# A change to a kernel

A Trainium2 kernel in Tile. Each change is traced through the code before it is run; then its result is given, and at the end why.

## The inputs

From the reference program:

~~~python
D_MODEL = 1024
BATCH = 1
SEQ = 2048
DEPTH = 1
D_MIX = D_MODEL
D_A = D_MIX // 2
D_B = D_MIX - D_A
CHUNK = 128
H_A = 4
HD_A = D_A // H_A
H_B = 4
HD_B = D_B // H_B
CONV_W = 31
D_FF = 4 * D_MODEL
IN_COLS = 2 * D_A + 2 * D_B
EPS = 1e-6
kernel_name = "hybrid_sgu_conformer_conv_block"
_drawn_inputs = setup_inputs
def setup_inputs(seed: int = 0) -> dict:
    key = jax.random.key(seed)
    ks = jax.random.split(key, 20)
    f32 = jnp.float32
    nrm = lambda k, shape, scale: jax.random.normal(k, shape, f32) * scale
    return {
        "x": jax.random.normal(ks[0], (BATCH, SEQ, D_MODEL), f32),
        "norm1_g": 1.0 + nrm(ks[1], (DEPTH, D_MODEL), 0.05),
        "w_in": nrm(ks[2], (DEPTH, D_MODEL, IN_COLS), D_MODEL ** -0.5),
        "sgu_ln_g": 1.0 + nrm(ks[3], (DEPTH, D_A), 0.05),
        "sgu_ln_b": nrm(ks[4], (DEPTH, D_A), 0.02),
        "sgu_w": nrm(ks[5], (DEPTH, H_A, CHUNK, CHUNK), CHUNK ** -0.5),
        "sgu_b": 1.0 + nrm(ks[6], (DEPTH, H_A, CHUNK), 0.1),
        "conv_w": nrm(ks[7], (DEPTH, CONV_W, D_B), CONV_W ** -0.5),
        "conv_b": nrm(ks[8], (DEPTH, D_B), 0.02),
        "conv_ln_g": 1.0 + nrm(ks[9], (DEPTH, D_B), 0.05),
        "conv_ln_b": nrm(ks[10], (DEPTH, D_B), 0.02),
        "w_out": nrm(ks[11], (DEPTH, D_MIX, D_MODEL), D_MIX ** -0.5),
        "norm2_g": 1.0 + nrm(ks[12], (DEPTH, D_MODEL), 0.05),
        "w_ff1": nrm(ks[13], (DEPTH, D_MODEL, D_FF), D_MODEL ** -0.5),
        "w_ff2": nrm(ks[14], (DEPTH, D_FF, D_MODEL), D_FF ** -0.5),
        "final_g": 1.0 + nrm(ks[15], (D_MODEL,), 0.05),
    }
def setup_inputs(seed=0):
    import zlib
    import numpy as np
    out = dict(_drawn_inputs(seed))
    spreads = {}
    factors = {'sgu_ln_g': 4.247,
     'sgu_ln_b': 24.792,
     'conv_b': 4.045,
     'conv_ln_b': 7.055,
     'conv_ln_g': 3.636,
     'sgu_b': 2.922}
    for name, (base, spread) in spreads.items():
        noise = np.random.default_rng([zlib.crc32(name.encode()), seed]).standard_normal(out[name].shape)
        drawn = base * np.exp(spread * noise) if base else spread * noise
        out[name] = __import__('jax').numpy.asarray(drawn.astype(out[name].dtype))
    for name, factor in factors.items():
        out[name] = (out[name] * factor).astype(out[name].dtype)
    return out
~~~

## The kernel

This version passes the check below. Parts that the changes do not touch are left out, as marked.

~~~python
from contextlib import ExitStack
from itertools import chain
import concourse.bass as bass
import concourse.tile as tile
from concourse import mybir
from concourse.masks import make_identity
from concourse._compat import with_exitstack
F32 = mybir.dt.float32
F32R = mybir.dt.float32r
BF16 = mybir.dt.bfloat16
AF = mybir.ActivationFunctionType
ALU = mybir.AluOpType
P = 128
D = 1024
S = 2048
NB = 4
TB = 512
KD = D // P
# ... lines 19 to 21 left out
EPS = 1e-6
V_G1, V_G2, V_LNG, V_LNB, V_CB, V_CG, V_CBE = 0, 8, 16, 20, 24, 28, 32
V_FG = 36
V_CW = 44
NV = V_CW + 4 * TAPS
SLOTS = 42
G_SLOTS = 7
# ... lines 29 to 37 stand in the diff
class Clocked:
    def __init__(self, engine, cost, clock=None):
        self.engine, self.cost, self.clock = engine, cost, clock or Clock()
    @property
    def time(self):
        return self.clock.time
    @time.setter
    def time(self, t):
        self.clock.time = t
# ... lines 47 to 56 left out
def hybrid_block_kernel(
# ... lines 58 to 62 left out
    w_v: bass.AP,
    w_o: bass.AP,
    w_1: bass.AP,
    w_2: bass.AP,
    sgu_wt: bass.AP,
    sgu_b: bass.AP,
    vecs: bass.AP,
    out: bass.AP,
):
    nc = tc.nc
    dve = Clocked(nc.vector, lambda n: 0.12 + n / 960.0)
    dsb = Clocked(nc.vector, lambda n: 0.15 + n / 640.0, dve.clock)
    gps = Clocked(nc.gpsimd, lambda n: 0.1 + n / 410.0)
    pe = Clocked(nc.tensor, lambda n: n / 2400.0)
    pe4 = Clocked(nc.tensor, lambda n: n / 1200.0, pe.clock)
    const = ctx.enter_context(tc.tile_pool(name="const", bufs=1))
    small = ctx.enter_context(tc.tile_pool(name="small", bufs=4))
    dram = ctx.enter_context(tc.tile_pool(name="dram", bufs=1, space=bass.MemoryType.DRAM))
    def pool(stack, name, bufs, psum=False):
        return stack.enter_context(tc.tile_pool(
            name=name, bufs=bufs, reuse_waits="tile",
            space=bass.MemoryType.PSUM if psum else bass.MemoryType.SB))
    slots = pool(ctx, "slots", SLOTS)
    gpool = pool(ctx, "gpool", G_SLOTS)
    t2 = pool(ctx, "t2", T_SLOTS)
    wsum = pool(ctx, "wsum", 6)
    banks = {}
    early = ctx.enter_context(ExitStack())
    banks["mm"] = pool(early, "ps_mm", 5, True)
    banks["cv"] = pool(early, "ps_cv", 1, True)
    banks["tp"] = pool(early, "ps_tp", 2, True)
    p_d = dram.tile([2, 4, P, 2, TB], F32, name="p_d")
# ... lines 95 to 100 stand in the diff
        return slots.tile([P, 2, 512], F32R, tag="s", name=name)
    def tmp(name, dtype=F32):
        return t2.tile([P, 512], dtype, tag="tmp", name=name)
    def bank(kind, name):
        return banks[kind].tile([P, 512], F32, tag=kind, name=name)
    def mm_tile(name):
        return bank("mm", name)
    def tp_tile(name):
        return bank("tp", name)
    def tiny(name, n=4):
        return small.tile([P, n], F32, tag=f"{name}{n}", name=name)
    def act_pair(name):
        return slot(f"{name}_hi", F32R), slot(f"{name}_lo", F32R)
    def split(src, hi, lo):
        nc.scalar.copy(hi, src)
        rest(src, hi, lo)
    def rest(src, hi, lo):
# ... lines 118 to 124 stand in the diff
        split(src, o[:, 0, :], o[:, 1, :])
        return o
    def halves(pair):
        return [(pair[0][:, a * 512:a * 512 + 512], pair[1][:, a * 512:a * 512 + 512])
                for a in range(2)]
    def mm3(ps, lhs, rhs, start, stop):
        (lh, ll), (rh, rl) = lhs, rhs
        for n, (a, b) in enumerate(((lh, rh), (lh, rl), (ll, rh))):
            pe.matmul(ps, a, b, start=start and n == 0, stop=stop and n == 2,
                      skip_group_check=True)
    def blk(hl, k):
        sl = slice(k * P, k * P + P)
        return hl[0][:, sl], hl[1][:, sl]
# ... lines 138 to 146 left out
    raws, loaded = [], []
    taken = [0]
    def load_w(n):
        while len(raws) < min(n, len(stream)):
            raw = slot("raw")
            nc.sync.dma_start(raw, stream[len(raws)])
            raws.append(raw)
    def prefetch(n):
        while len(loaded) < min(n, len(stream)):
            load_w(len(loaded) + 1)
            hi, lo = act_pair("w")
# ... lines 158 to 160 left out
    def next_w(ahead=AHEAD):
        prefetch(taken[0] + 1 + ahead)
        taken[0] += 1
        return loaded[taken[0] - 1]
# ... lines 165 to 174 left out
    def v(off, j):
        return vec[:, off + j:off + j + 1]
    def rsqrt(dst, src, mul):
        n = dst.shape[1]
        ve = tiny("ve")
        dve.tensor_scalar(ve[:, :n], src, mul, EPS, op0=ALU.mult, op1=ALU.add)
        nc.gpsimd.tensor_tensor(dst, ve[:, :n], nhalf.to_broadcast([P, n]), op=ALU.pow)
    def centre(mv, rs):
        rsqrt(rs, mv[:, :, 1], 1.0)
        nb = tiny("nb")
        dve.scalar_tensor_tensor(nb, mv[:, :, 0], -1.0, rs, op0=ALU.mult, op1=ALU.mult)
        return nb
    waiting, chains, tails = [], [], []
    def conv_chain(j, g, dst):
        acc = bank("cv", "acc")
        c = None
        for k in range(TAPS):
            cw = V_CW + j * TAPS + k
            w = vec[:, cw:cw + 1]
            if k == 0:
                dve.tensor_scalar(acc, g[:, 0:TB], w, v(V_CB, j), op0=ALU.mult, op1=ALU.add)
            else:
                if k == TAPS - 1:
                    c = tmp("c")
                dve.scalar_tensor_tensor(
                    acc if c is None else c, g[:, k:k + TB], w, acc, op0=ALU.mult, op1=ALU.add)
            yield
        tails.append([dve.time + LAG, conv_tail(j, c, dst)])
    def conv_tail(j, c, dst):
        pt = tp_tile("ct")
        st = small.tile([P, 4, 6], F32, tag="st", name="st")
        mv = small.tile([P, 4, 2], F32, tag="mv", name="mv")
        rs = tiny("rs")
        for i in range(4):
            pe4.transpose(pt[:, i * P:(i + 1) * P], c[:, i * P:(i + 1) * P], ident)
        for i in range(4):
            dve.bn_stats(st[:, i, :], pt[:, i * P:(i + 1) * P])
# ... lines 212 to 215 left out
        for i in range(4):
            nc.scalar.activation(
                c[:, i * P:(i + 1) * P], pt[:, i * P:(i + 1) * P], AF.Identity,
                scale=rs[:, i:i + 1], bias=nb[:, i:i + 1])
# ... lines 220 to 224 left out
        nc.scalar.activation(y, pb, AF.Silu, scale=v(V_CG, j), bias=v(V_CBE, j))
        dst.done(4 + j)
        yield None
    def background():
        for t in list(tails):
            if pe.time >= t[0]:
                t[0] = next(t[1])
                if t[0] is None:
                    tails.remove(t)
        while dve.time < pe.time - SLACK:
            while len(chains) < 1 and waiting:
                chains.append(waiting.pop(0))
            if not chains:
                dve.time = max(dve.time, pe.time - SLACK)
                return
            ch = chains.pop(0)
            if next(ch, 0) != 0:
                chains.append(ch)
    class Parts:
# ... lines 244 to 257 left out
        def done(self, k):
# ... lines 259 to 261 left out
        def reload(self):
            for p in range(4):
                while not {2 * p, 2 * p + 1} <= self.ready:
                    yield
                self.claim(p)
                nc.sync.dma_start(
                    self.pairs[p].rearrange("p (a t) -> p a t", a=2), p_d[self.b - 2, p])
                yield
    h = [[] for _ in range(NB)]
    parts = [Parts(b) for b in range(NB)]
    mix = [[] for _ in range(NB)]
    xr = [[] for _ in range(NB)]
    acc = [[] for _ in range(NB)]
    xt1 = [[] for _ in range(NB)]
    r2 = [const.tile([P, 4], F32, name=f"r2_{b}") for b in range(NB)]
    queue = []
    def tick(n=2):
        while n and queue:
            if next(queue[0], 0) == 0:
                queue.pop(0)
            else:
                n -= 1
        background()
    def drain(left=0):
        while len(queue) > left:
            if next(queue[0], 0) == 0:
                queue.pop(0)
            elif waiting or chains or tails:
                pe.time += 0.1
                background()
    def norm1(b, r):
        ss = tiny("ss")
        xin = []
        def load(i):
            xin.append(slot("xin"))
            nc.sync.dma_start(xin[i], x[(4 * b + i) * P:(4 * b + i + 1) * P, :])
# ... lines 298 to 302 left out
            junk = t2.tile([P, 1024], BF16, tag="tmp", name="junk")
            nc.scalar.activation(junk, xin[i], AF.Square, accum_out=ss[:, i:i + 1])
        rsqrt(r, ss, 1.0 / D)
    def spread(r, ps):
        dg = tmp("dg")
        n = r.shape[1]
        dsb.tensor_tensor(
            dg.rearrange("p (n t) -> p n t", t=P)[:, :n, :],
            ident.unsqueeze(1).to_broadcast([P, n, P]),
            r.unsqueeze(2).to_broadcast([P, n, P]), op=ALU.mult)
        yield
        pe4.matmul(ps, ones, dg[:, :n * P], start=True, stop=True)
    def make_h(b, h):
# ... lines 316 to 318 left out
        ps = tp_tile("rbc")
        yield from spread(r, ps)
        hf = []
        def load(k):
            hf.append(tmp("hf"))
            nc.sync.dma_start(hf[k], xt[b, k // 2, :, k % 2, :])
# ... lines 325 to 335 left out
    def split_mix(src, mix):
        pair = None
        for k in range(KD):
            if k % 2 == 0:
                pair = halves(act_pair("m"))
            while k not in src.ready:
                yield
            split(src.at[k], *pair[k % 2])
            mix.append(pair[k % 2])
            yield
    def load_resid(b, kp):
        t = slot("xr")
        nc.sync.dma_start(t, xt[b, kp].rearrange("p a t -> p (a t)"))
        xt1[b].append(t)
        xr[b] += [t[:, 0:512], t[:, 512:1024]]
    def load_resids(b):
        for kp in range(4):
            load_resid(b, kp)
            yield
    def square_add(acc, src, last=False):
        sq = tmp("sq")[:, :src.shape[1]]
        nc.scalar.activation(sq, src, AF.Square)
        if not acc or last:
            acc.append(sq)
        else:
            gps.tensor_tensor(acc[0], acc[0], sq, op=ALU.add)
    def feature_sums(acc, n):
        pc = tp_tile("ssum")
        for i in range(n):
            for k, sq in enumerate(acc):
# ... lines 366 to 374 stand in the diff
        for k in range(KD):
            mm3(ps, blk(w, k), h[k], k == 0, k == KD - 1)
        return ps
    halo = [None] * 4
    def stage_g(b, h, dst, late, r_rows=None):
        if b < 2:
            dst.claim(2, 3)
        for j in range(4):
            pg = columns(h, "pg")
            sg = tmp("sg")
            if r_rows is None:
                nc.scalar.activation(sg, pg, AF.Sigmoid)
            else:
                dve.tensor_tensor(sg, pg, r_rows, op=ALU.mult)
                nc.scalar.activation(sg, sg, AF.Sigmoid)
                nc.gpsimd.tensor_tensor(sg, sg, r_rows, op=ALU.mult)
            if late:
                late.pop()()
            tick()
            pv = columns(h, "pv")
            g = gpool.tile([P, HALO + TB], F32, tag="g", name="g")
            if b == 0:
                nc.gpsimd.memset(g[:, :HALO], 0.0)
            else:
                nc.gpsimd.tensor_copy(g[:, :HALO], halo[j])
            dve.tensor_tensor(g[:, HALO:], pv, sg, op=ALU.mult)
            if b < NB - 1:
                halo[j] = small.tile([P, HALO], F32, tag="halo", name="halo", bufs=5)
                nc.gpsimd.tensor_copy(halo[j], g[:, TB:])
            waiting.append(conv_chain(j, g, dst))
            tick()
    def stage_v(b, h, dst, r=None):
        ps = [mm_tile("pvv") for _ in range(4)]
        for kp in range(4):
            w = halves(next_w())
            for i in range(4):
                for a in range(2):
                    k = 2 * kp + a
                    mm3(ps[i], blk(h[k], i), w[a], k == 0, k == KD - 1)
            tick()
        mv = small.tile([P, 4, 2], F32, tag="mv", name="vmv")
        rs = tiny("rs")
        gv = []
        for i in range(4):
            gv.append(tmp("gv"))
            nc.scalar.activation(
                gv[i], ps[i], AF.Gelu, scale=1.0 if r is None else r[:, i:i + 1])
            st = small.tile([P, 6], F32, tag="vst", name="vst")
            dve.bn_stats(st, gv[i])
            dve.bn_aggr(mv[:, i, :], st)
        nb = centre(mv, rs)
        r_rows = None
        if r is not None:
            pr = tp_tile("rbc")
            for _ in spread(r, pr):
                pass
            r_rows = slot("r_rows")[:, :512]
# ... lines 432 to 444 left out
        late = []
        for j in range(4):
            pu = columns(h, "pu")
            u = dst.place(j, "u")
            if r_rows is not None:
                dve.tensor_tensor(u, pu, r_rows, op=ALU.mult)
            nc.scalar.activation(u, pu if r_rows is None else u, AF.Gelu)
            if j == 0:
                for i in range(4):
                    nc.scalar.activation(
                        gv[i], gv[i], AF.Identity, scale=rs[:, i:i + 1], bias=nb[:, i:i + 1])
            else:
                gate(*late.pop())
# ... lines 458 to 479 stand in the diff
        xk.append(slot("xk"))
        nc.sync.dma_start(xk[kp], xt[0, kp].rearrange("p a t -> p (a t)"))
    r0 = tiny("r1")
    stats = norm1(0, r0)
    next(stats)
    nc.sync.dma_start(wt, sgu_wt.rearrange("h s t -> s h t"))
# ... lines 486 to 489 left out
    for kp in range(4):
        prefetch(kp + 1)
        for a, hl in enumerate(halves(act_pair("h"))):
            xa = xk[kp][:, a * 512:a * 512 + 512]
            g1 = v(V_G1, 2 * kp + a)
            nc.scalar.activation(hl[0], xa, AF.Copy, scale=g1)
            dve.scalar_tensor_tensor(
                hl[1], xa, g1, hl[0].bitcast(F32), op0=ALU.mult, op1=ALU.subtract)
            h[0].append(hl)
    queue.append(stats)
    def make_cbias():
        for j in range(4):
            ps = tp_tile("rowsum")
            pe4.matmul(ps[:, :P], ones, wt[:, j, :], start=True, stop=True)
# ... lines 504 to 516 stand in the diff
    queue.append(split_mix(parts[0], mix[0]))
    queue.append(load_resids(0))
# ... lines 519 to 525 stand in the diff
    queue.append(load_resids(1))
    stage_g(3, h[3], parts[3], late)
    drain()
    BANK = {1: ("y", True), 2: ("x", True), 5: ("z", True), 6: ("y", False), 7: ("y", False),
            3: ("z", False), 4: ("y", False)}
    INTO = {1: (0, 0), 2: (0, 0), 5: (1, 1), 6: (0, 1), 7: (1, 1), 3: (0, 1), 4: (1, 0)}
    class Pipe:
        def __init__(self, items, name, post=None):
            self.items, self.name, self.post = list(items), name, post
            self.at, self.src, self.ops = [0] * 5, {}, {}
        def run(self, *upto):
            for s, n in zip(range(4, -1, -1), upto):
                while self.at[s] < min(n, len(self.items)):
                    self.one(s)
        def one(self, s):
            if s and self.at[s - 1] <= self.at[s]:
                self.one(s - 1)
            self.step(s, self.at[s])
            self.at[s] += 1
        def step(self, s, n):
# ... lines 546 to 551 stand in the diff
                self.ops[key] = slot2(self.name)
                nc.scalar.copy(self.ops[key][:, 0, :], self.src[key])
            elif s == 3:
                o = self.ops[key]
                rest(self.src.pop(key), o[:, 0, :], o[:, 1, :])
            elif self.post:
                self.post(key, self.ops.pop(key))
        def upto(self, n):
            for s in range(5):
                while self.at[s] < min(n, len(self.items)):
                    self.one(s)
        def get(self, key):
            n = next(n for n in range(len(self.items)) if self.items[n][0] == key)
            self.upto(n + 1)
            return self.ops.pop(key, None)
    def order_of(units):
        return ORDER if len(units) == 1 else ORDER2
    def left(src, units, tag):
        raw, sums = {}, {}
        def loader(m):
            def load():
                raw[m] = [slot("wraw"), slot("wraw")]
                for a in range(2):
                    nc.sync.dma_start(raw[m][a], src[m, a])
            return load
        def maker(m, i):
            def make():
                (r11, r12), (r21, r22) = [(t[:, :512], t[:, 512:]) for t in raw[m]]
                if i in (5, 6):
                    sums[m, i] = wsum.tile([P, 512], F32, tag="ws", name="ws")
# ... lines 582 to 588 stand in the diff
                dsb.tensor_tensor(out, x, y, op=op)
                return out
            return make
# ... lines 592 to 597 stand in the diff
            dsb.tensor_tensor(out, x, y, op=ALU.subtract)
        if i == 5:
            sub(b11, b12, b11)
        elif i == 6:
            sub(b11, b22, b11)
        elif i == 7:
            sub(b12, b22, b12)
# ... lines 605 to 775 stand in the diff
            fr[i] = slot("fraw")
            nc.sync.dma_start(fr[i], f_d[pair][n, i].rearrange("p m t -> p (m t)"))
        b = [[fr[0], fr[1]], [fr[2], fr[3]]]
        for i in DOWN:
            w2[i] = []
            for m in range(2):
                if pair == 0:
                    w2st.get(("w2", 2 * n + m, i))
                w2[i].append(slot2("w2o"))
# ... lines 785 to 789 left out
    gens = chain(*[f_ops(n // 8, n % 8, fops[n], w2s[n]) for n in range(16)])
    def finish(b, acc):
        for _ in range(4):
# ... lines 793 to 796 left out
        ps = tp_tile("rbc3")
# ... lines 798 to 805 left out
    def down_chunk(pair, n, after):
        ops, w2 = fops[8 * pair + n], w2s[8 * pair + n]
        bks = {}
        accs = down_accs[pair]
        done = [0, 0]
        for i, j in STEPS:
            bank_, first = BANK[i]
            a, t = INTO[i]
            if first:
                bks[bank_, j] = mm_tile("py")
            ps = bks[bank_, j]
            for m in range(2):
                hl = [o[:, m * 512:m * 512 + 512] for o in ops[i]]
# ... lines 819 to 822 left out
            if n == 7 and LAST[a, t] == i:
                done[t] += 1
                square_add(accs[t], x, done[t] == 8)
                if done[t] == 8:
                    queue.append(finish(2 * pair + t, accs[t]))
            if j == 3:
                after(n, i)
                beside(2)
            elif j == 1:
                beside(0)
# ... lines 833 to 848 stand in the diff
        def after(n, i):
            next(gens, 0)
            if n == 7 and pair == 0:
                for k in range(8):
                    if k * 7 // 8 == DOWN.index(i):
                        load_x1(2 + k % 2, k // 2)
        return after
    for pair in range(2):
        for n in range(8):
            down_chunk(pair, n, after_down(pair))
    drain()
_INS = ["x", "xt", "w_ct", "w_v", "w_o", "w_1", "w_2", "sgu_wt", "sgu_b", "vecs"]
def kernel(x, norm1_g, w_in, sgu_ln_g, sgu_ln_b, sgu_w, sgu_b, conv_w, conv_b,
# ... lines 862 to 869 left out
    w1, w2 = np.asarray(w_ff1)[0], np.asarray(w_ff2)[0]
# ... lines 871 to 890 left out
    for name in _INS:
        a = arrays[name]
        ins[f"in_{name}"] = a
        args.append(nc.dram_tensor(f"in_{name}", a.shape, mybir.dt.from_np(a.dtype), kind="ExternalInput").ap())
# ... lines 895 to 900 left out
~~~

## The check

Each version is built for the chip and then run in the instruction-level simulator with its race detector on. The run must end, and the outputs must be finite and agree with the reference within bounds. A version can fail by a data race, a semaphore race, a deadlock, NaN or inf, wrong values, a read of memory that it has not written, or a refusal by the build. The simulator fills memory that was never written with NaN and refuses most reads of bytes that still belong to an earlier tile. Tile gives a tile its slot at its first write; tiles of one tag take their slots in the order in which the code first writes them, while other ready work may be reordered; a deadlock over slots is found when the kernel is built. The race detector takes semaphore waits and drains, with what follows from them, as order. Queue order serves between TensorE's matmuls and transposes, except in the row-tile case below; on another engine it does not order a compute instruction's write after an earlier compute instruction's read, whatever the distance. It also counts as data races, when nothing orders them, two engines on one PSUM bank and 32-partition quadrant, reads included; two matmuls from different row tiles of one tiling mode into one bank and quadrant; and two Pool instructions in which different Q7 cores both read or both write the same 16 partitions, the cores being counted from each operand's start partition. A wait on an engine's compute instruction covers its earlier compute instructions. Most reads of SBUF or PSUM bytes last written under another tensor's name are refused, padding included.

## Change 1, to the kernel above

~~~diff
--- before.py
+++ after.py
@@ -29,9 +29,11 @@
 T_SLOTS = 10
 AHEAD = 3
 LAG = 1.5
+W2_PACE = (0.3, 0.5, 0.75)
 SLACK = 2.0
 ORDER = (1, 5, 6, 2, 7, 3, 4)
 ORDER2 = (1, 2, 5, 6, 7, 3, 4)
+GPS_LEAD = [5.0]
 class Clock:
     def __init__(self):
         self.time = 0.0
@@ -95,6 +97,7 @@
     x1_d = dram.tile([NB, 4, P, 1024], F32, name="x1_d")
     f_d = [dram.tile([8, 4, P, 2, TB], F32, name=f"f_d{i}") for i in range(2)]
     w2_d = dram.tile([8, 7, 2, P, 2, 512], F32, name="w2_d")
+    w1_d = dram.tile([2, 7, P, 2, 512], F32, name="w1_d")
     def slot(name, dtype=F32):
         return slots.tile([P, 1024], dtype, tag="s", name=name)
     def slot2(name):
@@ -118,7 +121,7 @@
         n = src.shape[1]
         for e in (gps, dsb):
             e.time = max(e.time, pe.time - 8.0)
-        e = gps if gps.time < max(pe.time + 5.0, dsb.time - 2.0) else dsb
+        e = gps if gps.time < max(pe.time + GPS_LEAD[0], dsb.time - 2.0) else dsb
         e.tensor_tensor(lo, src, hi.bitcast(F32), op=ALU.subtract)
     def split2(src, name):
         o = slot2(name)
@@ -366,9 +369,6 @@
                 pe4.matmul(pc[:, i:i + 1], sq[:, i * P:(i + 1) * P], ones[:, 0:1],
                            start=k == 0, stop=k == len(acc) - 1)
         return pc[:, :n]
-    def token_rms(acc, r):
-        yield
-        rsqrt(r, feature_sums(acc, r.shape[1]), 1.0 / D)
     def columns(h, name):
         w = next_w()
         ps = mm_tile(name)
@@ -458,22 +458,78 @@
             late.append((j, u))
             tick()
         return [lambda: gate(*late.pop())], r_rows
-    def stage_o(b, n=1):
+    due = []
+    def later(n, f):
+        due.append([n, f])
+    def beat():
+        now = []
+        for d in due:
+            d[0] -= 1
+            if d[0] <= 0:
+                now.append(d)
+        for d in now:
+            due.remove(d)
+            d[1]()
+        background()
+    def w_hi():
+        load_w(len(loaded) + 1)
+        hi, lo = act_pair("w")
+        nc.scalar.copy(hi, raws[len(loaded)])
+        loaded.append((hi, lo))
+    def w_lo(n):
+        rest(raws[n], *loaded[n])
+    def row_scale(b):
+        r = r2[b]
+        def spread_out():
+            ps = tp_tile("rbc")
+            g = spread(r, ps)
+            next(g)
+            def product():
+                next(g, 0)
+                later(1, lambda: nc.scalar.copy(r_rows[b // 2][:, b % 2, :], ps))
+            later(1, product)
+        def sums():
+            ps = feature_sums(acc[b], 4)
+            later(1, lambda: rsqrt(r, ps, 1.0 / D))
+            later(3, spread_out)
+        return sums
+    r_rows = {}
+    def stage_o(b, at):
+        if b % 2 == 0:
+            r_rows[b // 2] = slot("rr").rearrange("p (a t) -> p a t", a=2)
+        def evict(d, ps):
+            def square():
+                square_add(acc[b], xr[b][d], d == KD - 1)
+                if d == KD - 1:
+                    later(2, row_scale(b))
+            def go():
+                dve.tensor_tensor(xr[b][d], ps, xr[b][d], op=ALU.add)
+                later(1, square)
+                if d % 2:
+                    later(1, lambda: nc.sync.dma_start(x1_d[b, d // 2], xt1[b][d // 2]))
+                at(d)
+            return go
+        first = taken[0]
         for d in range(KD):
-            w, ps = next_w(1), mm_tile("po")
-            for k in range(KD):
-                while len(mix[b]) <= k:
-                    pe.time += 0.1
-                    tick()
-                mm3(ps, blk(w, (0, 4, 1, 5, 2, 6, 3, 7)[k]), mix[b][k], k == 0, k == KD - 1)
-                if k == 3:
-                    tick(n)
-            dve.tensor_tensor(xr[b][d], ps, xr[b][d], op=ALU.add)
-            square_add(acc[b], xr[b][d], d == KD - 1)
-            if d % 2:
-                nc.sync.dma_start(x1_d[b, d // 2], xt1[b][d // 2])
-            tick(n)
-        queue.append(token_rms(acc[b], r2[b]))
+            taken[0] += 1
+            ps = mm_tile("po")
+            for half in range(2):
+                while len(loaded) <= first + d:
+                    w_hi()
+                    w_lo(len(loaded) - 1)
+                w = loaded[first + d]
+                for k in range(4 * half, 4 * half + 4):
+                    mm3(ps, blk(w, (0, 4, 1, 5, 2, 6, 3, 7)[k]), mix[b][k], k == 0, k == KD - 1)
+                n = first + d + 2
+                if half == 0:
+                    load_w(min(n + 2, first + KD))
+                    while len(loaded) <= min(n, first + KD - 1):
+                        later(2, lambda k=len(loaded): w_lo(k))
+                        w_hi()
+                else:
+                    later(1, evict(d, ps))
+                beat()
+                at((d, half))
     xk = []
     for kp in range(4):
         load_w(min(kp + 1, 2))
@@ -504,13 +560,31 @@
             dve.scalar_tensor_tensor(
                 cbias[:, j, :], ps[:, :P], v(V_LNB, j), cbias[:, j, :], op0=ALU.mult, op1=ALU.add)
             yield
+    def first_units():
+        for m in range(2):
+            raw = [slot("wraw"), slot("wraw")]
+            for a in range(2):
+                nc.sync.dma_start(raw[a], w_1[m, a])
+            (r11, r12), (r21, r22) = [(t[:, :512], t[:, 512:]) for t in raw]
+            s1, s2 = [wsum.tile([P, 512], F32, tag="ws", name="ws") for _ in range(2)]
+            for i in ORDER:
+                yield
+                out, x, y, op = {
+                    5: (s1, r21, r22, ALU.add), 6: (s2, s1, r11, ALU.subtract),
+                    7: (r21, r21, r11, ALU.subtract), 3: (s1, r12, s2, ALU.subtract),
+                }.get(i, [{1: r11, 2: r12, 4: r22}.get(i), None, None, None])
+                if op is not None:
+                    gps.tensor_tensor(out, x, y, op=op)
+                o = split2(out, "w1o")
+                nc.sync.dma_start(w1_d[m, i - 1], o.bitcast(F32))
     queue.append(make_cbias())
-    late, r_rows = stage_v(0, h[0], parts[0], r0)
+    late, rows0 = stage_v(0, h[0], parts[0], r0)
     queue.append(make_h(1, h[1]))
-    stage_g(0, h[0], parts[0], late, r_rows)
+    stage_g(0, h[0], parts[0], late, rows0)
     drain()
     late, _ = stage_v(1, h[1], parts[1])
     queue.append(make_h(2, h[2]))
+    queue.append(first_units())
     stage_g(1, h[1], parts[1], late)
     drain()
     late, _ = stage_v(2, h[2], parts[2])
@@ -519,7 +593,12 @@
     stage_g(2, h[2], parts[2], late)
     drain()
     queue.append(make_h(3, h[3]))
-    stage_o(0)
+    with tc.manual_schedule():
+        stage_o(0, lambda d: tick(1))
+        for _ in range(10):
+            pe.time += 0.7
+            beat()
+            tick(1)
     drain()
     late, _ = stage_v(3, h[3], parts[3])
     queue.append(split_mix(parts[1], mix[1]))
@@ -546,6 +625,8 @@
             key, load, make = self.items[n]
             if s == 0:
                 load()
+            elif make is None:
+                pass
             elif s == 1:
                 self.src[key] = make()
             elif s == 2:
@@ -582,7 +663,7 @@
                 out, x, y, op = {
                     5: (sums.get((m, 5)), r21, r22, ALU.add),
                     6: (sums.get((m, 6)), sums.get((m, 5)), r11, ALU.subtract),
-                    7: (r21, r11, r21, ALU.subtract),
+                    7: (r21, *((r11, r21) if tag == "w2" else (r21, r11)), ALU.subtract),
                     3: (sums.get((m, 5)), r12, sums.get((m, 6)), ALU.subtract)}.get(i, [None] * 4)
                 if out is None:
                     return {1: r11, 2: r12, 4: r22}[i]
@@ -592,6 +673,178 @@
         for i in order_of(units):
             for m in units:
                 yield (tag, m, i), loader(m) if i == 1 else lambda: None, maker(m, i)
+    def stored(units, tag):
+        for i in order_of(units):
+            for m in units:
+                yield (tag, m, i), lambda key=(tag, m, i): fetch(key), None
+    def fetch(key):
+        wst.ops[key] = slot2("w1o")
+        nc.sync.dma_start(wst.ops[key].bitcast(F32), w1_d[key[1], key[2] - 1])
+    def product(i, m, bks, w, rhs):
+        kind, first = BANK[i]
+        if first:
+            bks[m, kind] = mm_tile("p" + kind)
+        ps = bks[m, kind]
+        for j in range(4):
+            mm3(ps, [w[:, n, j * P:(j + 1) * P] for n in range(2)],
+                [rhs[j][:, n, :] for n in range(2)], first and j == 0, j == 3)
+        return ps
+    def multiply(tag, groups, pair, out, at):
+        bks, rhs, n = {}, hops[pair], 0
+        for units in groups:
+            for i in order_of(units):
+                for m in units:
+                    w = wst.get((tag, m, i))
+                    out(m, i, product(i, m, bks, w, rhs[i]))
+                    used[0] += 1
+                    u = used[0]
+                    lag = (3, 4, 5, 7) if n > 16 else (2, 3, 4, 6)
+                    beat()
+                    wst.run(u, *(u + k for k in lag))
+                    beside()
+                    at(n)
+                    n += 1
+    UNITS = [[0, 1], *([m] for m in range(2, 14)), [14, 15]]
+    used = [0]
+    wst = Pipe(chain(*[(left(w_1, u, tag) if u[0] else stored(u, tag))
+                     for tag in ("u0", "u1") for u in UNITS]), "w1o")
+    def store_w2(key, o):
+        nc.scalar.dma_start(w2_d[key[1] // 2, key[2] - 1, key[1] % 2], o.bitcast(F32))
+    w2st = Pipe(chain(*[left(w_2, [m], "w2") for m in range(16)]), "w2p", store_w2)
+    pace = {"w2": 0.0, "done": 0.0}
+    def beside(n=1):
+        if pace["w2"]:
+            pace["done"] += pace["w2"]
+            k = int(pace["done"])
+            w2st.run(k - 1, k, k + 1, k + 1, k + 2)
+        tick(n)
+    hops = [{i: [None] * 4 for i in ORDER} for _ in range(2)]
+    def hop(pair, i, j):
+        b = 2 * pair
+        x11, x12 = xr[b][2 * j], xr[b + 1][2 * j] if i > 2 else None
+        x21, x22 = xr[b][2 * j + 1], xr[b + 1][2 * j + 1] if i > 2 else None
+        g1, g2 = v(V_G2, 2 * j), v(V_G2, 2 * j + 1)
+        src = {1: x11, 2: x21, 5: x11, 6: x11, 7: x12, 3: x22, 4: x11}[i]
+        def scaled():
+            x, g = {1: (x11, g1), 2: (x21, g2), 7: (x22, g2)}[i]
+            nc.scalar.activation(x, x, AF.Copy, scale=g)
+        def combine():
+            if i == 4:
+                dsb.tensor_tensor(x11, x21, x11, op=ALU.subtract)
+            else:
+                x, g, y = {5: (x12, g1, x11), 6: (x22, g2, x11), 7: (x12, g1, x22)}[i]
+                dsb.scalar_tensor_tensor(src, x, g, y, op0=ALU.mult, op1=ALU.subtract)
+        def high():
+            hops[pair][i][j] = slot2("hop")
+            nc.scalar.copy(hops[pair][i][j][:, 0, :], src)
+        def low():
+            o = hops[pair][i][j]
+            rest(src, o[:, 0, :], o[:, 1, :])
+        steps = {1: [scaled], 2: [scaled], 7: [scaled, combine], 3: []}.get(i, [combine])
+        for n, f in enumerate([*steps, high, low]):
+            later(n + 1, f)
+    def first_at(pair):
+        def at(d):
+            if isinstance(d, tuple):
+                n = 2 * d[0] + d[1]
+                if n < 8:
+                    hop(pair, 1 + n % 2, n // 2)
+                if n > 8:
+                    wst.run(*[used[0]] * 4, used[0] + (n - 7) * 5 // 8)
+                beside()
+            else:
+                hop(pair, 6 if d % 2 else 5, d // 2)
+        return at
+    REST = [(i, j) for i in ORDER2[4:] for j in range(4)]
+    def rest_at(pair, n):
+        for q, (i, j) in enumerate(REST):
+            if q * 3 // 4 == n:
+                hop(pair, i, j)
+    def up_out(pair):
+        kept = {}
+        def out(m, i, ps):
+            blk_ = INTO[i]
+            r = r_rows[pair][:, blk_[1], :]
+            def copy():
+                kept[m, blk_] = tmp("c")
+                nc.scalar.copy(kept[m, blk_], ps)
+            def finish():
+                if i == 4:
+                    src, c = ps, tmp("c")
+                else:
+                    c = kept.pop((m, blk_))
+                    src = c if i == 7 else ps
+                    dve.tensor_tensor(src, ps, c, op=ALU.add)
+                (dsb if i == 7 else dve).scalar_tensor_tensor(
+                    c, src, 0.0, r, op0=ALU.max, op1=ALU.mult)
+                later(1, lambda: nc.scalar.activation(c, c, AF.Square))
+                later(2, lambda: nc.scalar.dma_start(
+                    f_d[pair][m // 2, 2 * blk_[0] + blk_[1], :, m % 2, :], c))
+            later(1, copy if i in (1, 5, 6) else finish)
+        return out
+    def reopen_banks(phase, **count):
+        early.close()
+        st = ctx.enter_context(ExitStack())
+        for kind, n in count.items():
+            banks[kind] = pool(st, f"ps_{kind}_{phase}", n, True)
+        return st
+    def reload(b):
+        p = parts[b]
+        g = p.reload()
+        for _ in range(2):
+            next(g)
+            yield
+        for k in range(KD):
+            if k % 2 == 0:
+                pair = halves(act_pair("m"))
+                if k < 4:
+                    next(g)
+            nc.scalar.copy(pair[k % 2][0], p.at[k])
+            later(1, lambda k=k, hl=pair[k % 2]: rest(p.at[k], *hl))
+            mix[b].append(pair[k % 2])
+            yield
+    def at_up0(n):
+        rest_at(0, n)
+        pace["w2"] = W2_PACE[0] if 14 <= n < 98 else 0.0
+        n -= 98
+        if n == 3:
+            queue.append(reload(2))
+        if n in (6, 8, 10):
+            load_w(len(raws) + 1)
+        if n in (9, 11):
+            w_hi()
+            later(1, lambda k=len(loaded) - 1: w_lo(k))
+        if 9 <= n < 13:
+            load_resid(2, n - 9)
+    dve.cost, dsb.cost = (lambda n: 0.15 + n / 960.0), (lambda n: 0.15 + n / 512.0)
+    gps.cost = lambda n: 0.35 + n / 488.0
+    pe.cost = lambda n: 0.0135 + n / 2400.0
+    GPS_LEAD[0] = 1.5
+    def at_o2(d):
+        if d == (0, 0):
+            queue.append(reload(3))
+            pace["w2"] = W2_PACE[1]
+        if isinstance(d, tuple):
+            beside()
+            n = 2 * d[0] + d[1]
+            if 8 <= n < 12:
+                load_resid(3, n - 8)
+    with tc.manual_schedule():
+        stage_o(1, first_at(0))
+        multiply("u0", UNITS, 0, up_out(0), at_up0)
+        stage_o(2, at_o2)
+        pace["w2"] = 0.0
+        stage_o(3, first_at(1))
+    dn = {"x": [[] for _ in range(NB)]}
+    def load_x1(b, kp):
+        x = slot("x1")
+        nc.sync.dma_start(x, x1_d[b, kp])
+        dn["x"][b] += [x[:, 0:512], x[:, 512:1024]]
+    DOWN = (1, 5, 6, 3, 7, 2, 4)
+    STEPS = ([(1, j) for j in range(4)] + [(5, j) for j in range(3)] + [(6, j) for j in range(4)]
+             + [(3, j) for j in range(3)] + [(5, 3)] + [(7, j) for j in range(4)] + [(3, 3)]
+             + [(2, j) for j in range(4)] + [(4, j) for j in range(4)])
+    LAST = {(0, 0): 2, (1, 1): 7, (0, 1): 3, (1, 0): 4}
     def right(b, i, j):
         (b11, b12), (b21, b22) = b
         def sub(out, x, y):
@@ -605,171 +858,6 @@
         elif i == 4:
             sub(b11, b21, b11)
         return {1: b11, 2: b21, 5: b11, 6: b11, 7: b12, 3: b22, 4: b11}[i]
-    def product(i, m, bks, w, rhs):
-        kind, first = BANK[i]
-        if first:
-            bks[m, kind] = mm_tile("p" + kind)
-        ps = bks[m, kind]
-        for j in range(4):
-            mm3(ps, [w[:, n, j * P:(j + 1) * P] for n in range(2)],
-                [rhs[j][:, n, :] for n in range(2)], first and j == 0, j == 3)
-        return ps
-    due = []
-    def later(n, f):
-        due.append([n, f])
-    def step():
-        now = []
-        for d in due:
-            d[0] -= 1
-            if d[0] <= 0:
-                now.append(d)
-        for d in now:
-            due.remove(d)
-            d[1]()
-    def multiply(tag, groups, pair, out, after):
-        bks, rhs, more = {}, hops[pair], hop_pipe[pair]
-        n = 0
-        with tc.manual_schedule():
-            for g, units in enumerate(groups):
-                for s, i in enumerate(order_of(units)):
-                    for m in units:
-                        if n >= 4 and more.at[3] < 20:
-                            more.upto(4 * (ORDER2.index(i) - 1))
-                        w = wst.get((tag, m, i))
-                        out(m, i, product(i, m, bks, w, rhs[i]))
-                        used[0] += 1
-                        step()
-                        u = used[0]
-                        if n < 14:
-                            wst.run(u, u + 2, u + 3, u + 4, u + 5)
-                        else:
-                            wst.run(u, u + 3, u + 4, u + 5, u + 7)
-                        if n < 2:
-                            drain(1 - n)
-                        elif n < 14:
-                            k = 2 * (n - 2)
-                            more.run(k, k, k, k + 2, k + 2)
-                        n += 1
-                        beside()
-                    after(g, s, i)
-            while due:
-                step()
-    UNITS = [[0, 1], *([m] for m in range(2, 14)), [14, 15]]
-    used = [0]
-    wst = Pipe(chain(*[left(w_1, u, "u0") for u in UNITS], *[left(w_1, u, "u1") for u in UNITS]), "w1o")
-    def store_w2(key, o):
-        nc.scalar.dma_start(w2_d[key[1] // 2, key[2] - 1, key[1] % 2], o.bitcast(F32))
-    w2st = Pipe(chain(*[left(w_2, [m], "w2") for m in range(16)]), "w2p", store_w2)
-    pace = {"w2": 0.0, "done": 0.0}
-    def beside(n=1):
-        if pace["w2"]:
-            pace["done"] += pace["w2"]
-            k = int(pace["done"])
-            w2st.run(k - 1, k, k + 1, k + 1, k + 2)
-        tick(n)
-    def prefill():
-        u = used[0]
-        for n in range(u + 1, u + 4):
-            wst.run(u, n, n + 1, n + 2, n + 3)
-            yield
-    def quarter(tiles):
-        return [[t[:, a * 512:a * 512 + 512] for t in tiles] for a in range(2)]
-    def scale_rows(x, k, r):
-        dve.scalar_tensor_tensor(x, x, v(V_G2, k), r, op0=ALU.mult, op1=ALU.mult)
-    hops = [{i: [None] * 4 for i in ORDER} for _ in range(2)]
-    def first_factors(pair):
-        b, hop = 2 * pair, hops[pair]
-        ps = tp_tile("rbc2")
-        yield from spread(r2[b], ps)
-        for j in range(4):
-            for i in (1, 2):
-                scale_rows(xr[b][2 * j + i - 1], 2 * j + i - 1, ps)
-                hop[i][j] = split2(xr[b][2 * j + i - 1], "hop")
-                yield
-    row_scale = [None, None]
-    def other_scale(pair):
-        row_scale[pair] = tp_tile("rbc2")
-        yield from spread(r2[2 * pair + 1], row_scale[pair])
-    def other_items(pair):
-        b = 2 * pair
-        def maker(i, j):
-            def make():
-                b4 = [[xr[b + t][2 * j + a] for t in range(2)] for a in range(2)]
-                if i in (5, 6):
-                    scale_rows(b4[i - 5][1], 2 * j + i - 5, row_scale[pair])
-                return right(b4, i, j)
-            return make
-        for i in ORDER2[2:]:
-            for j in range(4):
-                yield (i, j), lambda: None, maker(i, j)
-    def put_hop(pair):
-        def put(key, o):
-            hops[pair][key[0]][key[1]] = o
-        return put
-    hop_pipe = [Pipe(other_items(pair), "hop", put_hop(pair)) for pair in range(2)]
-    queue.append(first_factors(0))
-    queue.append(prefill())
-    stage_o(1)
-    queue.append(other_scale(0))
-    def up_out(pair):
-        kept = {}
-        def out(m, i, ps):
-            blk_ = INTO[i]
-            if i in (1, 5, 6):
-                kept[m, blk_] = tmp("c")
-                nc.scalar.copy(kept[m, blk_], ps)
-                return
-            if i == 4:
-                c = tmp("c")
-                nc.scalar.activation(c, ps, AF.Relu)
-            else:
-                c = kept.pop((m, blk_))
-                dve.tensor_tensor(c, ps, c, op=ALU.add)
-            def square():
-                if i != 4:
-                    nc.scalar.activation(c, c, AF.Relu)
-                nc.scalar.activation(c, c, AF.Square)
-            def store():
-                nc.scalar.dma_start(
-                    f_d[pair][m // 2, 2 * blk_[0] + blk_[1], :, m % 2, :], c)
-            later(1, square)
-            later(2, store)
-        return out
-    def reopen_banks(phase, **count):
-        early.close()
-        st = ctx.enter_context(ExitStack())
-        for kind, n in count.items():
-            banks[kind] = pool(st, f"ps_{kind}_{phase}", n, True)
-        return st
-    def after_up0(g, s, i):
-        last = g == len(UNITS) - 1
-        pace["w2"] = 0.5 if 0 < g < len(UNITS) - 1 else 0.0
-        if waiting or chains:
-            dve.time -= 0.4
-        if last:
-            if s == 0:
-                queue.extend([parts[2].reload(), split_mix(parts[2], mix[2]), load_resids(2)])
-            tick(2)
-    dve.cost, dsb.cost = (lambda n: 0.18 + n / 960.0), (lambda n: 0.15 + n / 512.0)
-    pe.cost = lambda n: 0.0135 + n / 2400.0
-    multiply("u0", UNITS, 0, up_out(0), after_up0)
-    queue.extend([parts[3].reload(), split_mix(parts[3], mix[3]), load_resids(3)])
-    pace["w2"] = 0.4
-    stage_o(2)
-    queue.append(first_factors(1))
-    queue.append(prefill())
-    stage_o(3)
-    queue.append(other_scale(1))
-    dn = {"x": [[] for _ in range(NB)]}
-    def load_x1(b, kp):
-        x = slot("x1")
-        nc.sync.dma_start(x, x1_d[b, kp])
-        dn["x"][b] += [x[:, 0:512], x[:, 512:1024]]
-    DOWN = (1, 5, 6, 3, 7, 2, 4)
-    STEPS = ([(1, j) for j in range(4)] + [(5, j) for j in range(3)] + [(6, j) for j in range(4)]
-             + [(3, j) for j in range(3)] + [(5, 3)] + [(7, j) for j in range(4)] + [(3, 3)]
-             + [(2, j) for j in range(4)] + [(4, j) for j in range(4)])
-    LAST = {(0, 0): 2, (1, 1): 7, (0, 1): 3, (1, 0): 4}
     def f_ops(pair, n, ops, w2):
         fr = {}
         for i in (0, 1, 3, 2):
@@ -833,16 +921,20 @@
             else:
                 tick(1)
     down_accs = [[[], []], [[], []]]
-    def after_up1(g, s, i):
-        last = g == len(UNITS) - 1
-        pace["w2"] = 0.75 if 0 < g < len(UNITS) - 1 else 0.0
-        if last and s >= 1:
-            for n in range(2 * s - 2, 2 * s):
-                if n < 8:
-                    load_x1(n % 2, n // 2)
-            if s >= 4:
-                next(gens)
-    multiply("u1", UNITS, 1, up_out(1), after_up1)
+    def at_up1(n):
+        rest_at(1, n)
+        pace["w2"] = W2_PACE[2] if 14 <= n < 98 else 0.0
+        n -= 98
+        if n >= 2 and n % 2 == 0:
+            for k in range(n - 2, n):
+                if k < 8:
+                    load_x1(k % 2, k // 2)
+        if n >= 8 and n % 2 == 0:
+            next(gens)
+    with tc.manual_schedule():
+        multiply("u1", UNITS, 1, up_out(1), at_up1)
+        while due:
+            beat()
     reopen_banks("d", mm=7, tp=1)
     pace["w2"] = 0.0
     def after_down(pair):
~~~

### Trace

1. The diff, hunk by hunk.
- Constants: `W2_PACE` and `GPS_LEAD` are pacing values only.
- New DRAM tile `w1_d` [2,7,P,2,512].
- `rest` reads `GPS_LEAD[0]`, which picks Pool or Vector.
- `token_rms` goes; `row_scale` replaces it and fills `r_rows[b//2]` (slot tag "s").
- `stage_o` becomes a beat-driven loop with `due`, `later`, `beat`; it touches tag "mm", the `xr` tiles, `xt1` and `x1_d`.
- `first_units` splits two weight units into `w1_d`, using tags "s" and "ws".
- `stage_o(0)` runs under `manual_schedule`, followed by ten extra beats.
- `Pipe.step` accepts `make is None`; `left` flips the sign of operand 7 for the up weights.
- `hop`, `first_at`, `rest_at`, `up_out`, `reload`, `at_up0`, `at_o2` and `at_up1` replace the old factor pipes and after-hooks.

2. Algebra of the moved row scale. Formerly the factors carried r; now they carry only g2, and `up_out` computes `max(src, 0) * r` and then squares. As r is positive, (r·relu(z))² equals relu(r·z)². `r_rows[pair][:, blk_[1], :]` selects token half t, matching `INTO`. The algebra holds.

3. Sign of operand 7. `hop` for 7 forms x12·g1 − x22, the negative of the old x22 − x12. `left` for "u0"/"u1" and `first_units` both use r21 − r11, the negative of the old weight term. The product is unchanged, and "w2" keeps `(r11, r21)`.

4. `first_units` in ORDER 1,5,6,2,7,3,4: s1 = r21+r22, s2 = s1−r11, r21 = r21−r11, s1 = r12−s2. Each matches `left`. `w1_d[m, i-1]` is written for all seven i and both m, and the queue is drained before `stored` fetches them. Every read slice of `w1_d` therefore has a writer under that name.

5. `up_out` on PSUM. For i = 2, 3, 4 the bank is at its last use. For 7 the sum goes to `c` in SBUF, so bank y stays intact for 4. `dve.tensor_tensor(src, ps, c)` has one PSUM input and writes fp32 to PSUM, which VectorE may do. No illegal operand here.

6. Is `r_rows` half 1 ready for its first use? In `stage_o(1)`, number the beats 0..15 as n = 2d+half. `evict(7)` runs in beat 15, `square` in 16, `sums` in 18, `rsqrt` in 19, `spread_out` in 21, `product` in 22 and the copy in 23. The first finish with t = 1 is i = 7 at multiply step n = 8, beat 24. The copy is one beat earlier, so the read has its writer.

7. Are the late factors ready? `hop(6, 3)` is queued in beat 15 with low in beat 18, while i = 6 is first multiplied at n = 6, before beat 22. `hop(7, 3)` has q = 3, so it is queued at n = 2; i = 7 comes at n = 8. Both are present.

8. Now the in-place updates of x11. `hop` for 1 queues `scaled`, `high`, `low` at 1, 2, 3 beats; for 5 it queues `combine`, `high`, `low`. Both use `src = x11`, the same bytes `xr[b][2*j]`. `dsb.scalar_tensor_tensor(src, x, g, y, ...)` for 5 overwrites x11 with x12·g1 − x11. Question: does `low` of 1 always come before `combine` of 5?

9. First trip, `stage_o(1, first_at(0))`, d = 0, half 0. `beat()` is beat 0, then `at((0, 0))` calls `hop(0, 1, 0)`: counts 1, 2, 3 mean scaled in beat 1, high in beat 2, low in beat 3.

Half 1: `later(1, evict(d, ps))` is appended just before `beat()`, so `go` runs in beat 1 itself. It adds into `xr[1][0]` and calls `at(0)`, hence `hop(0, 5, 0)`. `now` is already fixed, so its combine has count 1 for beat 2.

Beat 2, in list order: `high` of 1 copies x11 to the first half of the hop tile, then `square`, then `combine` of 5 writes T1 = x12·g1 − x11 into x11.

Beat 3: `low` of 1 runs `rest(src, o[:, 0, :], o[:, 1, :])`, that is lo = x11 − hi, but x11 now holds T1.

10. Can anything shift these beats? `beside()` in `at` calls `w2st.run` and `tick`, which reach `background`, never `beat`. The `later` entries are counted individually, so leftovers cannot delay them. `w_lo` entries do not touch x11. Nothing lets `low` of 1 run earlier. Tile orders accesses by program order, so there is no race: the low half simply sees the overwritten tile.

11. Middle and last trips for comparison. j = 1: `hop(1, 1)` is queued after beat 2, low in beat 5; `hop(5, 1)` is queued in beat 5, combine in beat 6. Safe. j = 3: low in beat 9, combine of 5 in beat 14. Safe. For 5 against 6 at j = 0: low of 5 and combine of 6 both fall in beat 4, and low of 5 was appended first. Only factor 1 at j = 0 breaks. `stage_o(3, first_at(1))` repeats it for pair 1.

12. Effect. `mm3` forms lh·rh + lh·rl + ll·rh. With rl = T1 − hi, the main terms give lh·T1 rather than lh·x11 for 128 of the 512 features of that K half. Product 1 feeds bank y, and thus every output block. The data are finite and of order one, so the error is far beyond rounding.

13. Other places. `Pipe` with `make None` skips stages 1 to 4, and `fetch` has set `wst.ops`. `x1_d` stores of `xr[1]` are queued one beat after the add, while x12 and x22 are altered only from `rest_at` on. For `xr[0]`, the stores precede `stage_o(1)`. The slot total across the 42 "s" slots cannot be formed from the printed lines, so a slot deadlock stays possible but unshown.

14. Ranking: the overwritten x11 is certain on every schedule, since it lies in the emitted order itself. A deadlock over slots is the only rival that would be met earlier, and no printed line shows one. The forecast is a finished run whose output differs from the reference beyond the bounds.

Verdict before the run: it gives wrong values (chance of passing: 6 in 100).

### Result

The version deadlocked.

~~~text
DeadlockException: Deadlock detected!
Tile w_lo_7657 (needed by I-7686, InstTensorTensor from kernel.py::56) is waiting for a slot of tag 's' of pool 'slots' (bufs=42); all of that tag's slots are held by hop_7512, hop_7531, hop_7533, hop_7561, hop_7585, hop_7587, hop_7612, hop_7633, hop_7635, hop_7661, hop_7682, hop_7684, m_hi_7148, m_hi_7200, m_hi_7247, m_hi_7295, m_lo_7149, m_lo_7201, m_lo_7248, m_lo_7296, raw_7605, raw_7654, rr_7082, w1o_6927, w1o_6948, w1o_6976, w1o_7003, w1o_7029, w1o_7055, w1o_7079, w2p_7399, w2p_7433, w_hi_7656, wraw_7173, xr_6982, xr_7010, xr_7035, xr_7060, xr_7298, xr_7322, xr_7344, xr_7364.
If the tiles on a line above must be live at the same time, raise bufs= for their tag or give some of them another tag.
  line 988, in kernel: with tile.TileContext(nc, schedule_with_timeline_sim=True) as tc:
~~~

## Trying a fix

In `stage_o(3, first_at(1))`, beat 9, `w_lo_7657` is a 43rd tile: the holders are 12 `hop`, 8 `m`, 8 `xr`, 7 `w1o`, 2 `raw`, 2 `w2p` and one each of `wraw`, `rr`, `w_hi`. Beside the 2 `w2p` and 1 `wraw` left by the paused `w2st`, the seven `w1o`, numbered below `rr_7082`, come from `multiply("u0", ...)`. Its `wst.run(u, *(u + k for k in lag))` runs seven items past item 112 and fetches stored "u1" operands, unread until `multiply("u1", ...)`. `first_at` already stages these fetches late, up to five. So the "u0" pass must stop at its own items; cutting `w2st` frees only three. Apart from this, step 9's overwrite is real and would show next: factor 1's `low` must precede factor 5's `combine`.

~~~diff
--- before.py
+++ after.py
@@ -701,5 +701,5 @@
                     lag = (3, 4, 5, 7) if n > 16 else (2, 3, 4, 6)
                     beat()
-                    wst.run(u, *(u + k for k in lag))
+                    wst.run(u, *(min(u + k, len(wst.items) // 2 * (pair + 1)) for k in lag))
                     beside()
                     at(n)
@@ -743,5 +743,5 @@
         steps = {1: [scaled], 2: [scaled], 7: [scaled, combine], 3: []}.get(i, [combine])
         for n, f in enumerate([*steps, high, low]):
-            later(n + 1, f)
+            later(min(n + 1, 2) if i == 1 else n + 1, f)
     def first_at(pair):
         def at(d):
~~~

With the cap, `stage_o(3)` starts without `w1o` tiles; counted in code order its peak is about 40 of 42 slots, the five late fetches included. Factor 1's `high` and `low` now share beat 2, ahead of factor 5's `combine`. The main risk is the "u1" pass: near n = 92 the count touches 43 unless later matmuls free ready `w1o` tiles first, which they can. The down phase, partly unprinted, was never reached. A pass is likelier than not. Chance of passing: 71 in 100.

The patched version gave wrong values.

~~~text
output 0 (1, 2048, 1024): relative error 1.815e-01 (under 2e-2 is asked for); farthest at (0, 1562, 411): 0.9683444499969482 for 2.391570806503296
~~~

### A second try, on top of the first

The deadlock is gone; wrong values that it hid now show. `W2_PACE` advances `w2st` by 84·0.3 + 16·0.5 + 84·0.75 = 96.2 items, so `run` has loaded only items 0 to 97; the old paces reached 105. All of m = 14, items 98 to 104, is left to `w2st.get` in the down phase. There ("w2", 14, 1) is followed by ("w2", 15, 1), item 105, and `upto` takes each stage over items 99 to 105 before the next. So the make of item 103, i = 3, overwrites `sums[14, 5]` before item 99, i = 5, is copied and split: `w2_d` gets a wrong operand, read for all tokens. `upto` must carry each item through its stages before the next item; a faster pace would only hide that.

~~~diff
--- before.py
+++ after.py
@@ -639,7 +639,8 @@
                 self.post(key, self.ops.pop(key))
         def upto(self, n):
-            for s in range(5):
-                while self.at[s] < min(n, len(self.items)):
-                    self.one(s)
+            for k in range(1, min(n, len(self.items)) + 1):
+                for s in range(5):
+                    while self.at[s] < k:
+                        self.one(s)
         def get(self, key):
             n = next(n for n in range(len(self.items)) if self.items[n][0] == key)
~~~

Item 99 is now copied, split and stored before item 103 is made, so `sums[14, 5]` still holds its sum when read. The catch-up keeps fewer `w2p` and `wraw` tiles live at once, so the 42 slots should suffice as they did in the last run. `wst.get` normally finds its item finished and changes nothing. What could remain is another value fault behind this one in unprinted lines; recounting the factors, signs and row scales shows none. Chance of passing: 90 in 100.

The patched version passed the check.

The run confirms that the three edits together cure the faults; factor 1's earlier `low` was not tested alone, and the patched version was not run on a chip. The patch gives up the "u0" tail's prefetch across `stage_o(2)` and `upto`'s stage-wise batching. "the old paces reached 105" is false of the loads it speaks of: 85·0.5 + 2·0.4 + 85·0.75 = 107.05, so they loaded items 0 to 108; 105 is the last item that they stored. The load from `w2_d` in the down phase stands in left-out lines; by `BANK` and `INTO`, product 5 enters only the output blocks with t = 1, so the wrong operand spoils half of the tokens, 1562 among them. That the "u0" pass "must stop at its own items" is unproven: a looser cap, which lets a few of the seven fetches through, went untried.

## Why change 1 failed

A slot stays taken until its tile's last use, so a prefetch for a later phase counts in the phases between. The run-on is old; before the change `first_factors` opened at most 8 hops in `stage_o(3)`, whereas `first_at` opens those of factors 5 and 6 as well, under `manual_schedule`.

The second rule: Tile keeps accesses to the same bytes, where one of them writes, in the order in which the code issues them, so the copy and split of an operand built in a reused tile must be issued before any make that overwrites it. `upto` issued all makes of a batch first. The old paces had stored every operand of m = 14 before the down phase, which hid this.

On a chip. The build stops while the instructions are being ordered, so no program exists and nothing reaches a chip.

The trace in hindsight. Step 13 went wrong: "The slot total across the 42 "s" slots cannot be formed from the printed lines". It can, as far as the 42 holders go: `stage_o`, `hop`, `fetch`, `reload`, `load_resid` and the `w2st` pacing are printed. The last trip of `multiply`, u = 112 with lag 7, was never run by hand. Step 4 noted that `fetch` reads written bytes but not how long its slots live. Step 14's "no printed line shows one" is false for the same reason, and a slot deadlock stops the build before any values exist.

Step 1 called `W2_PACE` one of the "pacing values only". It also decides which operands are left for `upto` to make in one batch; the run with wrong values came from there.

Steps 8 to 11 recount correctly.

To carry over. When a prefetch pipe over shared slots runs on past the end of one phase, and a change touches the pipe or adds tiles to a phase after it, run the last trips by hand and count the tiles they open that only a later phase consumes. Add them, with any pipe stage left half done by a pace set to zero, to the peak of the phase in between. When a pace changes, count also what the pipe leaves undone, and trace the catch-up that finishes it for tiles overwritten before they are read.
